# A change to a kernel

A Trainium2 kernel in raw Bass for eight cores. Each change is traced through the code before it is run; then its result is given, and at the end why.

## The inputs

From the reference program:

~~~python
D_MODEL = 2048
BATCH = 2
SEQ = 4096
DEPTH = 1
ROPE_THETA = 500000.0
EPS = 1e-6
A_GROUPS = 8
A_GROUP_DIM = 128
A_WIDTH = A_GROUPS * A_GROUP_DIM
CHUNK = 128
B_HEADS = 8
B_KV_HEADS = 2
B_HEAD_DIM = 128
B_WIDTH = B_HEADS * B_HEAD_DIM
IDX_HEADS = 16
IDX_DIM = 64
TOPK_MAX = 256
Q_BLOCK = 128
M_HEADS = 4
M_HEAD_DIM = 256
M_WIDTH = M_HEADS * M_HEAD_DIM
MEM_LEN = 256
SPLIT_SIZES = (
    A_WIDTH, A_WIDTH, A_WIDTH,
    B_WIDTH, B_KV_HEADS * B_HEAD_DIM, B_KV_HEADS * B_HEAD_DIM,
    B_WIDTH,
    IDX_HEADS * IDX_DIM, IDX_DIM, IDX_HEADS,
    M_WIDTH, M_WIDTH,
    D_MODEL, D_MODEL, D_MODEL,
)
D_IN = sum(SPLIT_SIZES)
SPLIT_OFFSETS = tuple(int(o) for o in np.cumsum(SPLIT_SIZES)[:-1])
def setup_inputs(seed: int = 0) -> dict:
    key = jax.random.key(seed)
    ks = jax.random.split(key, 24)
    f32 = jnp.float32
    nrm = lambda k, shape, scale: jax.random.normal(k, shape, f32) * scale
    L = DEPTH
    return {
        'x': jax.random.normal(ks[0], (BATCH, SEQ, D_MODEL), f32),
        'mem': jax.random.normal(ks[1], (BATCH, MEM_LEN, D_MODEL), f32),
        'positions': jnp.arange(SEQ, dtype=jnp.int32)[None, :]
                     + jax.random.randint(ks[2], (BATCH, 1), 0, 1024, dtype=jnp.int32),
        'norm_gain': 1.0 + nrm(ks[3], (L, D_MODEL), 0.01),
        'w_in': nrm(ks[4], (L, D_MODEL, D_IN), D_MODEL ** -0.5),
        'gmlp_ln_gain': 1.0 + nrm(ks[5], (L, A_WIDTH), 0.01),
        'gmlp_ln_bias': nrm(ks[6], (L, A_WIDTH), 0.01),
        'spatial_w': nrm(ks[7], (L, A_GROUPS, CHUNK, CHUNK), CHUNK ** -0.5),
        'spatial_b': 1.0 + nrm(ks[8], (L, A_GROUPS, CHUNK), 0.1),
        'w_branch_a': nrm(ks[9], (L, A_WIDTH, D_MODEL), A_WIDTH ** -0.5),
        'q_norm_gain': 1.0 + nrm(ks[10], (L, B_HEAD_DIM), 0.01),
        'k_norm_gain': 1.0 + nrm(ks[11], (L, B_HEAD_DIM), 0.01),
        'idx_k_ln_gain': 1.0 + nrm(ks[12], (L, IDX_DIM), 0.01),
        'idx_k_ln_bias': nrm(ks[13], (L, IDX_DIM), 0.01),
        'w_branch_b': nrm(ks[14], (L, B_WIDTH, D_MODEL), B_WIDTH ** -0.5),
        'mem_norm_gain': 1.0 + nrm(ks[15], (L, D_MODEL), 0.01),
        'w_mem_kv': nrm(ks[16], (L, D_MODEL, 2 * M_WIDTH), D_MODEL ** -0.5),
        'mem_q_norm_gain': 1.0 + nrm(ks[17], (L, M_HEAD_DIM), 0.01),
        'mem_k_norm_gain': 1.0 + nrm(ks[18], (L, M_HEAD_DIM), 0.01),
        'w_branch_m': nrm(ks[19], (L, M_WIDTH, D_MODEL), M_WIDTH ** -0.5),
        'w_out': nrm(ks[20], (L, D_MODEL, D_MODEL), D_MODEL ** -0.5),
    }
~~~

## The kernel

This version passes the check below. Parts that the changes do not touch are left out, as marked.

~~~python
import numpy as np
import concourse.bass as bass
import concourse.mybir as mybir
from concourse.bass_utils import run_bass_kernel_spmd
F32 = mybir.dt.float32
BF16 = mybir.dt.bfloat16
I32 = mybir.dt.int32
AF = mybir.ActivationFunctionType
ALU = mybir.AluOpType
AX = mybir.AxisListType
D = 2048
SEQ = 4096
NB = 8
NOWN = NB * 128
# ... lines 15 to 38 left out
    def mark(self, *event):
        self.n += self.step
        self.table[event] = self.n
        return self.sem
    def at(self, *event):
        return self.sem, self.table[event] if self.counted else self.table.get(event, 1)
# ... lines 45 to 54 left out
        before, self.tenant[bank] = self.tenant[bank], drained
# ... lines 56 to 59 left out
class Mem:
# ... lines 61 to 63 left out
    def tile(self, name, free, dtype):
# ... lines 65 to 73 left out
        elif len(free) == 3:
            ap = ap.rearrange("p (a b c) -> p a b c", a=free[0], b=free[1], c=free[2])
        return ap
class Prog:
# ... lines 78 to 84 left out
        self.DVE = self.counter("dve_done")
        self.POOL = self.counter("pool_done")
# ... lines 87 to 107 left out
    def declare(self):
        def di(name, shape, dt=F32):
            return self.nc.dram_tensor(name, list(shape), dt, kind="ExternalInput").ap()
# ... lines 111 to 130 left out
        self.iq_d = self.nc.dram_tensor("iq_rows", [NB, 128, 1024], BF16, kind="Internal").ap()
        self.q_d = self.nc.dram_tensor("q_rows", [NB, 128, 1024], BF16, kind="Internal").ap()
        self.y = self.nc.dram_tensor("y", [NOWN, D], F32, kind="ExternalOutput").ap()
    def plan(self):
        m = self.m = Mem(self.nc)
        self.psum = self.nc.alloc_psum_tensor("ps", [128, 8, 512], F32)
        self.ident = m.tile("ident", [128], BF16)
# ... lines 138 to 142 left out
        self.iwf = m.tile("iwf", [NB, 16], F32)
# ... lines 144 to 190 left out
        self.diag = [m.tile(f"diag{i}", [16, 128], BF16) for i in range(2)]
        self.relu = [m.tile(f"relu{i}", [2, 512], BF16) for i in range(2)]
# ... lines 193 to 214 left out
        self.qb.append(m.tile("qb1", [8, 128], BF16))
        self.zr = [m.tile(f"zr{i}", [512], BF16) for i in range(2)]
        zr_top = m.top
        self.relu.append(m.tile("relu2", [2, 512], BF16))
# ... lines 219 to 227 left out
        self.wbuf_late.append(m.tile("wl1", [16, 512], BF16))
# ... lines 229 to 239 left out
        self.vln = m.tile("vln", [NB, 1024], BF16)
# ... lines 241 to 254 left out
        self.sg.append(m.tile("sg2", [512], F32))
# ... lines 256 to 263 left out
        self.wbuf_late.append(m.tile("wl2", [16, 512], BF16))
# ... lines 265 to 270 left out
        self.wbuf_late.append(m.tile("wl3", [16, 512], BF16))
# ... lines 272 to 284 left out
        b, before = self.banks.take(name, drained)
# ... lines 286 to 303 left out
    def dve_const(self, e):
        e.memset(self.ones, 1.0).then_inc(self.DVE.mark("const", 0), 1)
        e.wait_ge(*self.POOL.at("const", 1))
        e.tensor_copy(out=self.ident, in_=self.identf).then_inc(self.DVE.mark("const", "all"), 1)
# ... lines 308 to 341 left out
    def pe_tr(self, e, t):
        e.wait_ge(*self.DVE.at("k", "xs", t))
        for half in range(2):
# ... lines 345 to 348 left out
            for c in range(8):
                kc = half * 8 + c
                i = e.transpose(out=pb[:, c * 128:(c + 1) * 128], in_=self.xs_of(t)[:, kc * 128:(kc + 1) * 128], identity=self.ident)
# ... lines 352 to 371 left out
    def pe_ktr(self, e, g):
        b, before = self.banks.take(("k", "ktr", g), (self.DVE, "k", "kT", g))
# ... lines 374 to 377 left out
        for h in range(2):
            for tt in range(4):
                i = e.transpose(out=pb[:, h * 512 + tt * 128:h * 512 + (tt + 1) * 128], in_=self.kn[g % 2][:, tt, h * 128:(h + 1) * 128], identity=self.ident)
        i.then_inc(self.PE.mark("k", "ktr", g), 1)
        b, before = self.banks.take(("k", "itr", g), (self.ACT, "k", "ikT", g))
# ... lines 383 to 386 left out
        for tt in range(4):
            i = e.transpose(out=pb[:, tt * 128:(tt + 1) * 128], in_=self.ikd[:, tt, :], identity=self.ident)
# ... lines 389 to 405 left out
    def act_keys(self, e, t):
# ... lines 407 to 411 left out
        if self.own(t):
            e.activation(out=self.iwf[:, t // 4, :], in_=ps[:, 320:336], func=AF.Copy, scale=float(0.25 * 0.125)).then_inc(self.ACT.mark("iw", t // 4), 1)
# ... lines 414 to 453 left out
    def dve_trig(self, e):
# ... lines 455 to 459 left out
        e.tensor_tensor(out=ang, in0=self.posf.unsqueeze(2).to_broadcast([128, 32, 24]), in1=self.row(R_INV).unsqueeze(1).to_broadcast([128, 32, 24]), op=ALU.mult).then_inc(self.DVE.mark("k", "tg", 0), 1)
        e.wait_ge(*self.DVE.at("k", "tg", 0))
        for which in range(2):
# ... lines 463 to 466 left out
            e.tensor_scalar(out=ki, in0=ang, scalar1=1.0 / (2 * PI), scalar2=None, op0=ALU.mult).then_inc(self.DVE.mark("k", "tg", 2 + which), 1)
# ... lines 468 to 470 left out
            e.scalar_tensor_tensor(out=rr, in0=kf, scalar=-2 * PI, in1=ang, op0=ALU.mult, op1=ALU.add).then_inc(self.DVE.mark("k", "tg", 6 + which), 1)
            e.wait_ge(*self.DVE.at("k", "tg", 6 + which))
            e.tensor_scalar(out=rr, in0=rr, scalar1=-PI, scalar2=PI, op0=ALU.max, op1=ALU.min).then_inc(self.DVE.mark("k", "ang", which), 1)
    def dve_xs(self, e, t):
# ... lines 475 to 482 left out
        e.scalar_tensor_tensor(out=self.xs_of(t), in0=self.x[t % 4], scalar=sm[:, 2:3], in1=self.gain, op0=ALU.mult, op1=ALU.mult).then_inc(self.DVE.mark("k", "xs", t), 1)
# ... lines 484 to 499 left out
    def dve_keys(self, e, t):
# ... lines 501 to 509 left out
        for h in range(2):
            e.scalar_tensor_tensor(out=self.kn[g % 2][:, tt, h * 128:(h + 1) * 128], in0=ps[:, h * 128:(h + 1) * 128], scalar=ks[:, 6 + h:7 + h], in1=self.row(R_GK), op0=ALU.mult, op1=ALU.mult).then_inc(self.DVE.mark("k", "kn", t, h), 1)
        e.tensor_scalar(out=self.ikc[g % 2][:, tt, :], in0=ps[:, 256:320], scalar1=ks[:, 0:1], scalar2=ks[:, 5:6], op0=ALU.subtract, op1=ALU.mult).then_inc(self.DVE.mark("k", "ikn", t), 1)
# ... lines 513 to 532 left out
    def pool_rope(self, e, ev, x1, x2, cos, sin, tmp, before):
# ... lines 534 to 536 left out
        e.tensor_tensor(out=a, in0=x1, in1=cos, op=ALU.mult).then_inc(self.POOL.mark(*ev, "r", 0), 1)
        e.tensor_tensor(out=b, in0=x2, in1=sin, op=ALU.mult).then_inc(self.POOL.mark(*ev, "r", 1), 1)
        e.tensor_tensor(out=c, in0=x2, in1=cos, op=ALU.mult).then_inc(self.POOL.mark(*ev, "r", 2), 1)
        e.tensor_tensor(out=d, in0=x1, in1=sin, op=ALU.mult).then_inc(self.POOL.mark(*ev, "r", 3), 1)
        e.wait_ge(*self.POOL.at(*ev, "r", 3))
        e.tensor_tensor(out=x1, in0=a, in1=b, op=ALU.subtract).then_inc(self.POOL.mark(*ev, "r", 4), 1)
        e.tensor_tensor(out=x2, in0=c, in1=d, op=ALU.add).then_inc(self.POOL.mark(*ev), 1)
    def pool_kv(self, e):
        e.wait_ge(*self.ACT.at("k", "trig", 1))
        e.wait_ge(*self.CONST.at("all"))
        for g in range(8):
            ts = slice(4 * g, 4 * g + 4)
            ikc = self.ikc[g % 2]
            e.wait_ge(*self.DVE.at("k", "ikn", 4 * g + 3))
            e.tensor_tensor(out=ikc, in0=ikc, in1=self.row(R_GIK).unsqueeze(1).to_broadcast([128, 4, 64]), op=ALU.mult).then_inc(self.POOL.mark("k", "ikg", g), 1)
            e.wait_ge(*self.POOL.at("k", "ikg", g))
            e.tensor_tensor(out=ikc, in0=ikc, in1=self.row(R_BIK).unsqueeze(1).to_broadcast([128, 4, 64]), op=ALU.add).then_inc(self.POOL.mark("k", "ikb", g), 1)
            kn = self.kn[g % 2].rearrange("p t (h d) -> p t h d", h=2)
            cosk = self.cos24[:, ts, 0:16].unsqueeze(2).to_broadcast([128, 4, 2, 16])
            sink = self.sin24[:, ts, 0:16].unsqueeze(2).to_broadcast([128, 4, 2, 16])
            tk = [r.rearrange("p (t h d) -> p t h d", t=4, h=2) for r in self.rt]
            self.pool_rope(e, ("k", "rope", g), kn[:, :, :, 0:16], kn[:, :, :, 16:32], cosk, sink, tk, ("k", "irope", g - 1) if g >= 1 else None)
            ti = [r[:, 0:32].rearrange("p (t d) -> p t d", t=4) for r in self.rt]
            self.pool_rope(e, ("k", "irope", g), ikc[:, :, 0:8], ikc[:, :, 8:16], self.cos24[:, ts, 16:24], self.sin24[:, ts, 16:24], ti, ("k", "rope", g))
            e.wait_ge(*self.POOL.at("k", "irope", g))
            if g >= 1:
                e.wait_ge(*self.PE.at("k", "itr", g - 1))
            e.tensor_copy(out=self.ikd.rearrange("p t (y d) -> p t y d", y=2), in_=ikc.unsqueeze(2).to_broadcast([128, 4, 2, 64])).then_inc(self.POOL.mark("k", "ikd", g), 1)
            if g == 4:
                self.pool_w(e, 0, self.w_in, O_IQ, 512, None)
            if g == 5:
                self.pool_w(e, 1, self.w_in, O_IQ + 512, 512, None)
    def q_where(self, u):
        return u // 8, u % 8, slice((u % 8) * 128, (u % 8 + 1) * 128)
    def pe_q(self, e):
        for u in range(32):
            ch, i, qs = self.q_where(u)
            if i == 0:
                e.wait_ge(*self.W[ch % 2].at("w", ch))
            drained = (self.ACT, "q", "n", u) if u < 16 else (self.DVE, "q", "n", u, 3)
            self.pe_proj(e, ("q", "raw", u), drained, lambda k: self.hT[:, k, qs], lambda k: self.wbuf[ch % 2][:, k, :])
            if u == 2:
                self.pe_ktr(e, 7)
            if u >= 2:
# ... lines 581 to 587 stand in the diff
        if before:
            e.wait_ge(*before[0].at(*before[1:]))
        e.wait_ge(*self.POOL.at("q", "rope", u))
        pb = self.bank_bf(b)
        for c in range(4):
            i = e.transpose(out=pb[:, c * 128:(c + 1) * 128], in_=self.qn[u % 4][:, c * 128:(c + 1) * 128], identity=self.ident)
        i.then_inc(self.PE.mark("q", "tr", u), 1)
    def act_q(self, e):
        for u in range(34):
            if u < 32:
                ch, i, qs = self.q_where(u)
                ps = self.bank(self.banks.of(("q", "raw", u)))
                e.wait_ge(*self.PE.at("q", "raw", u))
                if u < 16:
                    if u >= 4:
                        e.wait_ge(*self.PE.at("q", "tr", u - 4))
                    e.activation(out=self.qn[u % 4], in_=ps, func=AF.Copy).then_inc(self.ACT.mark("q", "n", u), 1)
                else:
                    ss = self.qss[u % 2]
                    if u >= 18:
                        e.wait_ge(*self.DVE.at("q", "n", u - 2, 3))
                    for h in range(4):
                        if h == 0:
                            e.wait_ge(*(self.ACT.at("q", "sq", u - 1, 3) if u > 16 else self.ACT.at("k", "ksq", 31, 1)))
                        else:
                            e.wait_ge(*self.ACT.at("q", "sq", u, h - 1))
                        e.activation(out=self.qsq, in_=ps[:, h * 128:(h + 1) * 128], func=AF.Square, scale=float(128 ** -0.5), accum_out=ss[:, h:h + 1]).then_inc(self.ACT.mark("q", "sq", u, h), 1)
                    e.wait_ge(*self.ACT.at("q", "sq", u, 3))
                    e.activation(out=ss[:, 4:8], in_=ss[:, 0:4], func=AF.Sqrt, bias=self.col(C_EPS), scale=1.0).then_inc(self.ACT.mark("q", "sd", u), 1)
            if u == 2:
                self.act_ikT(e, 7)
            if u == 4:
                self.act_sq(e, 32)
                self.act_sd(e, 32)
            if u in (6, 9):
                self.act_hT(e, 32 if u == 6 else 33)
            if u == 7:
                self.act_sq(e, 33)
# ... lines 626 to 631 stand in the diff
        pb = self.bank_bf(self.banks.of(("q", "tr", u)))
        e.wait_ge(*self.SPILL[u % 4].at(u - 4))
        e.activation(out=self.qst[u % 4], in_=pb[:, 0:512].rearrange("p (c t) -> p c t", c=4), func=AF.Copy).then_inc(self.ACT.mark("q", "T", u), 1)
    def dve_q(self, e):
        e.tensor_scalar(out=self.gqs, in0=self.row(R_GQ), scalar1=float(128 ** -0.5), scalar2=None, op0=ALU.mult).then_inc(self.DVE.mark("gqs"), 1)
        for u in range(2, 34):
            if u == 2:
                self.dve_kT(e, 7)
            if 16 <= u < 32:
                ps = self.bank(self.banks.of(("q", "raw", u)))
                ss = self.qss[u % 2]
                e.wait_ge(*self.ACT.at("q", "sd", u))
                e.reciprocal(out=ss[:, 8:12], in_=ss[:, 4:8]).then_inc(self.DVE.mark("q", "rs", u), 1)
                e.wait_ge(*self.DVE.at("q", "rs", u))
                e.wait_ge(*self.PE.at("q", "tr", u - 4))
                if u == 16:
                    e.wait_ge(*self.DVE.at("gqs"))
                for h in range(4):
                    e.scalar_tensor_tensor(out=self.qn[u % 4][:, h * 128:(h + 1) * 128], in0=ps[:, h * 128:(h + 1) * 128], scalar=ss[:, 8 + h:9 + h], in1=self.gqs, op0=ALU.mult, op1=ALU.mult).then_inc(self.DVE.mark("q", "n", u, h), 1)
            if u in (4, 7):
                self.dve_xs(e, 32 if u == 4 else 33)
            if u in (6, 9):
                self.dve_hT(e, 32 if u == 6 else 33)
            if u < 18:
                e.wait_ge(*self.PE.at("q", "tr", u - 2))
                if u >= 6:
                    e.wait_ge(*self.SPILL[(u - 2) % 4].at(u - 6))
                pb = self.bank_bf(self.banks.of(("q", "tr", u - 2)))
                e.tensor_copy(out=self.qst[(u - 2) % 4], in_=pb[:, 0:512].rearrange("p (c t) -> p c t", c=4)).then_inc(self.DVE.mark("q", "T", u - 2), 1)
    def sp_q(self, e):
        for u in range(32):
            ch, i, qs = self.q_where(u)
            e.wait_ge(*(self.DVE if u < 16 else self.ACT).at("q", "T", u))
            dst = (self.iq_d if u < 16 else self.q_d)[i, :, ch % 2 * 512:ch % 2 * 512 + 512]
            e.dma_start(out=dst, in_=self.qst[u % 4].rearrange("p c t -> p (c t)")).then_inc(self.SPILL[u % 4].mark(u), 16)
        for u in range(28, 32):
            e.wait_ge(*self.SPILL[u % 4].at(u))
    def pool_q(self, e):
        e.dma_start(out=self.cmnegb, in_=self.cmneg_d).then_inc(self.CM.mark("all"), 16)
        for u in range(32):
            ch, i, qs = self.q_where(u)
            if u in (2, 3):
                self.pool_fill_w(e, u - 2)
            if u in (8, 16):
                self.pool_w(e, ch + 1, self.w_in, O_BQ + (ch - 1) * 512, 512, ("q", "raw", u - 1))
            if u < 16:
                e.wait_ge(*self.ACT.at("q", "n", u))
                nh, hd, f0 = 8, 8, 16
            else:
                e.wait_ge(*self.DVE.at("q", "n", u, 3))
                nh, hd, f0 = 4, 16, 0
            qn = self.qn[u % 4].rearrange("p (h d) -> p h d", h=nh)
            cos = self.cos24[:, 4 * i, f0:f0 + hd].unsqueeze(1).to_broadcast([128, nh, hd])
# ... lines 685 to 690 stand in the diff
        return [(kvh, kt) for kvh in range(2) for kt in range(4 * (i + 1))]
    def idx_back(self, i, n, back):
        n -= back
        while n < 0 and i > 0:
            i -= 1
            n += 8 * (i + 1)
        return (i, n) if n >= 0 else None
    def att_back(self, i, n, back):
        n -= back
        while n < 0 and i > 0:
# ... lines 701 to 711 stand in the diff
        ticks = [("prod0", i, 0)]
        f, done = 0, []
        for n, (c, p) in enumerate(self.idx_steps(i)):
# ... lines 715 to 722 stand in the diff
                ticks.append(masks.pop(0))
            ticks += done
            done = []
            while f * steps < (n + 1 - first) * nu * 16:
                ticks += self.fill_ticks(u0 + f // 16, f % 16)
                if f % 16 == 15:
                    done = [ticks.pop()]
                f += 1
        return ticks + [("S", i, i)] + done
    def fill_ticks(self, u, k):
        ticks = [("fill", u, k)]
        if k == 15:
            if self.fill_load(u) != self.fill_load(u + 1) and self.fill_load(u) + 2 < 16:
                ticks.append(("wf", self.fill_load(u) + 2, 0))
            ticks.append(("filled", u, 0))
        return ticks
    def att_ticks(self, i):
        nt = 4 * (i + 1)
        ticks = [("logit0", i, 0)]
        for n in range(2 * nt):
            ticks.append(("att", i, n))
            if n == nt + 1:
# ... lines 745 to 752 stand in the diff
                u1 = u0 + 2 if i == NB - 2 else u0 + nu
                masks = self.mask_ticks(i)
                for f in range(32):
                    if f % 8 == 0 and masks:
                        order.append(masks.pop(0))
                    order += self.fill_ticks(u1 - 2 + f // 16, f % 16)
            order += self.att_ticks(i)
            if i == NB - 2:
                for f in range(32, 16 * (nu - 2)):
                    order += self.fill_ticks(u0 + f // 16, f % 16)
        return order
    def fill_where(self, u):
        if u < 16:
            return 0, u % 8, slice(u // 8 * 512, (u // 8 + 1) * 512)
        n = u % 16
        return u // 16, n // 2, slice((n % 2) * 512, (n % 2 + 1) * 512)
    def fill_load(self, u):
        return u // 2 if u < 16 else 8 + (u - 16) // 4
    def fill_last(self, q):
        return 2 * q + 1 if q < 8 else 16 + 4 * (q - 8) + 3
    def pool_fill_w(self, e, q):
        if q >= 2:
            e.wait_ge(*self.PE.at("fill", self.fill_last(q - 2)))
        else:
            e.wait_ge(*self.DVE.at("k", "xs", 31))
        col0 = O_BZ + q % 4 * 256 if q < 8 else O_AU + (q - 8) * 256 if q < 12 else O_AZ + (q - 12) * 256
        src = self.w_in.rearrange("(c p) n -> p c n", p=128)[:, :, col0:col0 + 256]
        e.dma_start(out=self.wf[q % 2], in_=src).then_inc(self.WF[q % 2].mark(q), 16)
    def pe_fill(self, e, u, k):
        kind, c, hs = self.fill_where(u)
        if k == 0:
            q = self.fill_load(u)
            if u == 0 or self.fill_load(u - 1) != q:
                e.wait_ge(*self.WF[q % 2].at(q))
            b, before = self.banks.take(("fill", u), (self.ACT, "filled", u), (5, 7)[u % 2])
            if before:
                e.wait_ge(*before[0].at(*before[1:]))
        wc = c % 2 * 128
        i = e.matmul(self.bank(self.banks.of(("fill", u))), lhsT=self.wf[self.fill_load(u) % 2][:, k, wc:wc + 128], rhs=self.hT[:, k, hs], start=(k == 0), stop=(k == 15))
        if k == 15:
            i.then_inc(self.PE.mark("fill", u), 1)
    def act_fill(self, e, u):
        kind, c, hs = self.fill_where(u)
        e.wait_ge(*self.PE.at("fill", u))
        if kind == 2 and u >= 34:
            e.wait_ge(*self.POOL.at("gated", u - 2))
        out = (self.BT[:, c, hs], self.AT[:, c, hs], self.zr[u % 2])[kind]
        e.activation(out=out, in_=self.bank(self.banks.of(("fill", u))), func=AF.Gelu if kind == 1 else AF.Silu).then_inc(self.ACT.mark("filled", u), 1)
    def pool_fill(self, e, u):
        kind, c, hs = self.fill_where(u)
        if kind == 2:
            e.wait_ge(*self.ACT.at("filled", u))
            e.tensor_tensor(out=self.AT[:, c, hs], in0=self.AT[:, c, hs], in1=self.zr[u % 2], op=ALU.mult).then_inc(self.POOL.mark("gated", u), 1)
    def sp_dsa(self, e):
        for i in range(NB + 2):
            if i < NB:
                if i >= 2:
                    e.wait_ge(*self.PE.at("masked", i - 2))
                e.dma_start(out=self.iqb[i % 2], in_=self.iq_d[i].rearrange("p (c t) -> p c t", c=8)).then_inc(self.IQ[i % 2].mark(i), 16)
            q = i if i < 2 else i - 2
            if i < 2 or q >= 2:
                if q >= 2:
                    e.wait_ge(*self.PE.at("sum", q - 2, 8 * (q - 1) - 1))
                e.dma_start(out=self.qb[q % 2], in_=self.q_d[q].rearrange("p (c t) -> p c t", c=8)).then_inc(self.Q[q % 2].mark(q), 16)
    def pe_prod(self, e, i, n):
        c, p = self.idx_steps(i)[n]
        b0 = n % 2 * 2
        for sub in range(2):
            b, before = self.banks.take(("prod", i, n, sub), (self.ACT, "relu", i, n), b0 + sub)
            if before:
                e.wait_ge(*before[0].at(*before[1:]))
        for sub in range(2):
            half = slice(sub * 64, (sub + 1) * 64)
            m = e.matmul(self.bank(b0 + sub), lhsT=self.iqb[i % 2][half, p, :], rhs=self.ikT[half, c * 512:(c + 1) * 512], start=True, stop=True)
        m.then_inc(self.PE.mark("prod", i, n), 1)
    def pe_idx(self, e, i, n):
        steps = self.idx_steps(i)
        c, p = steps[n]
        last = c == i
        if p == 0:
            b, before = self.banks.take(("score", i, c), (self.ACT, "S", i, c), (4, 6)[c % 2])
# ... lines 834 to 842 stand in the diff
        if p == 7 and last:
            e.wait_ge(*self.CM.at("all"))
            e.matmul(b, lhsT=self.ident, rhs=self.cmnegb, start=False, stop=True).then_inc(self.PE.mark("masked", i), 1)
    def act_relu(self, e, i, n):
        e.wait_ge(*self.PE.at("prod", i, n))
        back = self.idx_back(i, n, 3)
        if back:
            e.wait_ge(*self.PE.at("wsum", *back))
        b0 = n % 2 * 2
        e.activation(out=self.relu_of(i, n), in_=self.psum[:, b0:b0 + 2, :], func=AF.Relu).then_inc(self.ACT.mark("relu", i, n), 1)
    def relu_of(self, i, n):
        return self.relu[(4 * i * (i + 1) + n) % 3]
    def act_score(self, e, i, c):
        if i >= 2:
# ... lines 857 to 872 stand in the diff
            e.wait_ge(*DVE.at("lm", i))
            e.tensor_tensor(out=self.lmin, in0=self.lmin, in1=Sv, op=ALU.add).then_inc(DVE.mark("lm2", i), 1)
            e.wait_ge(*DVE.at("lm2", i))
            e.tensor_reduce(out=lo0, in_=self.lmin, axis=AX.X, op=ALU.min).then_inc(DVE.mark("lo", i), 1)
        else:
            e.tensor_reduce(out=self.gmax, in_=Sv.rearrange("p (j g) -> p g j", g=TOPK), axis=AX.X, op=ALU.max).then_inc(DVE.mark("gmax", i), 1)
            e.wait_ge(*DVE.at("gmax", i))
            e.tensor_reduce(out=hi0, in_=self.gmax, axis=AX.X, op=ALU.max).then_inc(DVE.mark("hi", i), 1)
            e.tensor_reduce(out=lo0, in_=self.gmax, axis=AX.X, op=ALU.min).then_inc(DVE.mark("lo", i), 1)
        e.wait_ge(*DVE.at("lo", i))
        e.tensor_tensor(out=tmp, in0=lo0, in1=lo0, op=ALU.mult).then_inc(DVE.mark("b1", i), 1)
        e.wait_ge(*DVE.at("b1", i))
        e.scalar_tensor_tensor(out=tmp, in0=hi0, scalar=hi0, in1=tmp, op0=ALU.mult, op1=ALU.add).then_inc(DVE.mark("b2", i), 1)
        e.wait_ge(*DVE.at("b2", i))
        e.tensor_scalar(out=tmp, in0=tmp, scalar1=1.0, scalar2=-1.0e-4, op0=ALU.add, op1=ALU.mult).then_inc(DVE.mark("b3", i), 1)
        e.wait_ge(*DVE.at("b3", i))
        e.tensor_tensor(out=lo0, in0=lo0, in1=tmp, op=ALU.add).then_inc(DVE.mark("b4", i), 1)
        e.wait_ge(*DVE.at("b4", i))
        e.tensor_tensor(out=tmp, in0=hi0, in1=lo0, op=ALU.subtract).then_inc(DVE.mark("b5", i), 1)
        e.wait_ge(*DVE.at("b5", i))
        e.tensor_scalar(out=tmp, in0=tmp, scalar1=1.0e-6, scalar2=None, op0=ALU.add).then_inc(DVE.mark("b6", i), 1)
        e.wait_ge(*DVE.at("b6", i))
        e.tensor_scalar(out=self.wtab, in0=self.pow2, scalar1=tmp, scalar2=None, op0=ALU.mult).then_inc(DVE.mark("b7", i), 1)
        e.wait_ge(*DVE.at("b7", i))
        e.tensor_tensor(out=mid, in0=lo0, in1=self.wtab[:, 0:1], op=ALU.add).then_inc(DVE.mark("mid", i, -1), 1)
        for k in range(NIT):
            e.wait_ge(*DVE.at("mid", i, k - 1))
            e.tensor_scalar(out=self.junkb[:, 0:nk], in0=Sv, scalar1=mid, scalar2=0.0, op0=ALU.is_ge, op1=ALU.add, accum_out=cnt).then_inc(DVE.mark("cnt", i, k), 1)
            e.wait_ge(*DVE.at("cnt", i, k))
            e.tensor_scalar(out=tmp, in0=cnt, scalar1=TOPK - 0.5, scalar2=self.wtab[:, k:k + 1], op0=ALU.is_ge, op1=ALU.mult).then_inc(DVE.mark("up", i, k), 1)
            e.wait_ge(*DVE.at("up", i, k))
            e.scalar_tensor_tensor(out=mid, in0=tmp, scalar=self.wtab[:, k + 1:k + 2], in1=mid, op0=ALU.subtract, op1=ALU.add).then_inc(DVE.mark("mid", i, k), 1)
        e.wait_ge(*DVE.at("mid", i, NIT - 1))
        e.tensor_tensor(out=thr, in0=mid, in1=self.wtab[:, NIT:NIT + 1], op=ALU.subtract).then_inc(DVE.mark("thr", i), 1)
        e.wait_ge(*DVE.at("thr", i))
        nt = 4 * (i + 1)
        n8s = [min(8, nt - c8 * 8) for c8 in range((nt + 7) // 8)]
        for c8 in range(len(n8s) + 1):
            if c8 < len(n8s):
# ... lines 912 to 914 left out
                e.tensor_scalar(out=self.negc[c8 % 2][:, 0:n8 * 128], in0=S[:, c8 * 1024:c8 * 1024 + n8 * 128], scalar1=thr, scalar2=-30000.0, op0=ALU.is_lt, op1=ALU.mult).then_inc(DVE.mark("negc", i, c8), 1)
            if c8 >= 1:
                d, n8 = c8 - 1, n8s[c8 - 1]
                e.wait_ge(*self.PE.at("mT", i, d))
                if i >= 1 and d == 0:
                    e.wait_ge(*self.PE.at("sum", i - 1, 8 * i - 1))
                pb = self.bank_bf(self.banks.of(("mT", i, d)))
                e.tensor_copy(out=self.negmT[:, d * 8:d * 8 + n8, :], in_=pb[:, 0:n8 * 128].rearrange("p (c t) -> p c t", c=n8)).then_inc(DVE.mark("negmT", i, d), 1)
    def pe_mask(self, e, i, c8):
        n8 = min(8, 4 * (i + 1) - c8 * 8)
        b, before = self.banks.take(("mT", i, c8), (self.DVE, "negmT", i, c8), (6, 7 if i < NB - 2 else 4)[c8 % 2])
# ... lines 926 to 929 left out
        for t8 in range(n8):
            m = e.transpose(out=pb[:, t8 * 128:(t8 + 1) * 128], in_=self.negc[c8 % 2][:, t8 * 128:(t8 + 1) * 128], identity=self.ident)
        m.then_inc(self.PE.mark("mT", i, c8), 1)
    def pe_logit(self, e, i, n):
        kvh, kt = self.att_steps(i)[n]
        b, before = self.banks.take(("logit", i, n), (self.ACT, "P", i, n), n % 4)
# ... lines 936 to 938 left out
        e.matmul(lg4, lhsT=self.kT[:, kvh, kt * 128:(kt + 1) * 128], rhs=self.qb[i % 2][:, 4 * kvh:4 * kvh + 4, :], start=True, stop=False)
        e.wait_ge(*self.DVE.at("negmT", i, kt // 8))
        e.matmul(lg4, lhsT=self.ident, rhs=self.negmT[:, kt, :].unsqueeze(1).to_broadcast([128, 4, 128]), start=False, stop=True).then_inc(self.PE.mark("logit", i, n), 1)
    def pe_att(self, e, i, n):
        nt = 4 * (i + 1)
        kvh, kt = self.att_steps(i)[n]
        if kt == 0:
            for name, bank in (("o", (7, 5)[kvh]), ("os", (4, 6)[kvh])):
                b, before = self.banks.take((name, i, kvh), (self.ACT, name, i, kvh), bank)
                if before:
                    e.wait_ge(*before[0].at(*before[1:]))
        e.wait_ge(*self.ACT.at("P", i, n))
        if n + 4 < 2 * nt:
            self.pe_logit(e, i, n + 4)
        e.matmul(self.bank((7, 5)[kvh]), lhsT=self.Vt[:, kt, kvh * 128:(kvh + 1) * 128], rhs=self.Pb[n % 4], start=(kt == 0), stop=(kt == nt - 1))
        e.matmul(self.bank((4, 6)[kvh]), lhsT=self.ones, rhs=self.Pb[n % 4], start=(kt == 0), stop=(kt == nt - 1)).then_inc(self.PE.mark("sum", i, n), 1)
    def act_p(self, e, i, n):
        e.wait_ge(*self.PE.at("logit", i, n))
        back = self.att_back(i, n, 4)
        if back:
            e.wait_ge(*self.PE.at("sum", *back))
        e.activation(out=self.Pb[n % 4], in_=self.bank(self.banks.of(("logit", i, n))), func=AF.Exp).then_inc(self.ACT.mark("P", i, n), 1)
    def act_fin(self, e, i, kvh):
        e.wait_ge(*self.PE.at("sum", i, 4 * (i + 1) * (kvh + 1) - 1))
        if i + kvh >= 1:
            e.wait_ge(*self.POOL.at("BT", *((i, 0) if kvh else (i - 1, 1))))
        e.activation(out=self.osb, in_=self.bank((7, 5)[kvh]), func=AF.Copy).then_inc(self.ACT.mark("o", i, kvh), 1)
        e.activation(out=self.rsum, in_=self.bank((4, 6)[kvh]), func=AF.Ln).then_inc(self.ACT.mark("os", i, kvh), 1)
        e.wait_ge(*self.ACT.at("os", i, kvh))
        e.activation(out=self.rsum, in_=self.rsum, func=AF.Exp, scale=-1.0).then_inc(self.ACT.mark("rs", i, kvh), 1)
    def pool_fin(self, e, i, kvh):
        e.wait_ge(*self.ACT.at("rs", i, kvh))
        e.tensor_tensor(out=self.osb, in0=self.osb, in1=self.rsum, op=ALU.mult).then_inc(self.POOL.mark("on", i, kvh), 1)
        e.wait_ge(*self.POOL.at("on", i, kvh))
        e.wait_ge(*self.ACT.at("filled", 7 if i < 4 else 15))
        four = lambda ap: ap.rearrange("p (h t) -> p h t", h=4)
        bt = self.BT[:, 4 * kvh:4 * kvh + 4, i * 128:(i + 1) * 128]
        e.tensor_tensor(out=bt, in0=four(self.osb), in1=bt, op=ALU.mult).then_inc(self.POOL.mark("BT", i, kvh), 1)
    def pe_dsa(self, e):
# ... lines 978 to 984 stand in the diff
                self.pe_idx(e, i, n)
            elif kind == "mask":
                self.pe_mask(e, i, n)
            elif kind == "fill":
                self.pe_fill(e, i, n)
            elif kind == "logit0":
                e.wait_ge(*self.Q[i % 2].at(i))
                for m in range(4):
                    self.pe_logit(e, i, m)
            elif kind == "att":
                self.pe_att(e, i, n)
    def act_dsa(self, e):
        for kind, i, n in self.dsa_order():
            if kind == "idx":
                self.act_relu(e, i, n)
            elif kind == "S":
                self.act_score(e, i, n)
            elif kind == "att":
                self.act_p(e, i, n)
            elif kind == "fin":
                self.act_fin(e, i, n)
# ... lines 1006 to 1018 stand in the diff
            elif kind == "wf":
                self.pool_fill_w(e, i)
            elif kind == "mask" and i == NB - 1 and n == 0:
                self.pool_weight(e, "km", 0)
                self.pool_weight(e, "vm", 0)
    def weights(self):
        w = {}
        w["km", 0] = (0, self.w_mkv, 0, ("fill", 47))
        w["vm", 0] = (1, self.w_mkv, 1024, ("masked", 7))
        w["mq", 0] = (2, self.w_in, O_MQ, ("sum", 7, 63))
        w["km", 1] = (0, self.w_mkv, 512, ("km", "raw", 1, 1))
        w["vm", 1] = (1, self.w_mkv, 1536, ("vm", 0, 1))
        w["mq", 1] = (0, self.w_in, O_MQ + 512, ("km", "raw", 3, 1))
        w["mz", 0] = (1, self.w_in, O_MZ, ("vm", 1, 1))
        w["mz", 1] = (2, self.w_in, O_MZ + 512, ("mq", "raw", 3, 1))
        w["av", 0] = (0, self.w_in, O_AV, ("mq", "raw", 7, 1))
        w["av", 1] = (1, self.w_in, O_AV + 512, ("M", "z", 7))
        for q in range(12):
            col = (O_GB, O_GM, O_GA)[q % 3] + q // 3 * 512
            free = ("y", 8 * (q - 2) + 7) if q >= 3 else (("M", "z", 15), ("A", "v", 7, 0), ("A", "v", 7, 1))[q]
            w["g", q] = (2 if q == 0 else (q + 1) % 2, self.w_in, col, free)
        for q in range(4):
            w["out", q] = ((3, 1, 0, 3)[q], self.w_out, q * 512, (None, ("y", 87), ("y", 95), ("out", 7))[q])
        return w
    def pool_weight(self, e, *name):
        slot, dram, col0, free = self.weights()[name]
        if free is not None:
            e.wait_ge(*self.PE.at(*free))
        src = dram.rearrange("(c p) n -> p c n", p=128)[:, :, col0:col0 + 512]
        e.dma_start(out=self.wbuf_late[slot], in_=src).then_inc(self.WL[slot].mark(*name), 16)
    def w_buf(self, *name):
        return self.wbuf_late[self.weights()[name][0]]
    def pe_weight(self, e, *name):
        e.wait_ge(*self.WL[self.weights()[name][0]].at(*name))
    def gate_where(self, n):
        return n // 8, n // 2, slice((n % 2) * 512, (n % 2 + 1) * 512)
    def gate_on_vector(self, n):
        return (n // 2 % 4 + n % 2) % 2 == 0
# ... lines 1057 to 1069 left out
    def dve_gate_unit(self, e, site, XT, n, after=None):
        if self.gate_on_vector(n):
# ... lines 1072 to 1075 left out
            e.tensor_tensor(out=XT[:, c, hs], in0=XT[:, c, hs], in1=self.zr[n % 4], op=ALU.mult).then_inc(self.DVE.mark(site, "gated", n), 1)
    def pool_gate_unit(self, e, site, XT, n, after=None):
        if not self.gate_on_vector(n):
# ... lines 1079 to 1082 left out
            e.tensor_tensor(out=XT[:, c, hs], in0=XT[:, c, hs], in1=self.zr[n % 4], op=ALU.mult).then_inc(self.POOL.mark(site, "gated", n), 1)
# ... lines 1084 to 1091 left out
        b, before = self.banks.take((site, "ss", u), (self.ACT, site, "ln", u))
# ... lines 1093 to 1116 left out
    def dve_mnorm(self, e, site, u):
        n = self.norm_width(site)
        e.wait_ge(*self.ACT.at(site, "rstd", u))
        for dc in range(2):
            dst = self.kmT[:, 2 * u + dc, :] if site == "km" else self.mqT[:, 2 * (u // 2) + dc, self.half_of(u)]
            gain = self.col(C_GMK0 + dc) if site == "km" else self.gms[:, dc:dc + 1]
            e.scalar_tensor_tensor(out=dst, in0=self.bank(self.banks.of((site, "raw", u, dc)))[:, 0:n], scalar=gain, in1=self.msd[u % 2][:, 0:n], op0=ALU.mult, op1=ALU.mult).then_inc(self.DVE.mark(site, "n", u, dc), 1)
# ... lines 1124 to 1157 left out
        b, before = self.banks.take(("ms", u), (self.ACT, "mln", u))
# ... lines 1159 to 1249 left out
    def dve_mem(self, e):
        e.tensor_scalar(out=self.gms[:, 0:2], in0=self.col(C_GMQ0, 2), scalar1=float(256 ** -0.5), scalar2=None, op0=ALU.mult).then_inc(self.DVE.mark("gms"), 1)
# ... lines 1252 to 1254 left out
        for u in range(8):
            for dc in range(2):
                e.wait_ge(*self.PE.at("mo", u, dc))
                e.wait_ge(*self.ACT.at("mrs", u))
                e.tensor_tensor(out=self.MT[:, 2 * (u // 2) + dc, self.half_of(u)], in0=self.bank(self.banks.of(("mo", u, dc))), in1=self.msd[u % 2], op=ALU.mult).then_inc(self.DVE.mark("MT", u, dc), 1)
# ... lines 1260 to 1272 left out
    def sp_gmlp(self, e):
        e.wait_ge(*self.PE.at("sum", NB - 1, 8 * NB - 1))
# ... lines 1275 to 1278 left out
    def pool_gmlp(self, e):
# ... lines 1280 to 1283 left out
        for i in range(NB):
            t1 = self.vt[i % 3]
            e.wait_ge(*self.DVE.at("vn", i))
            e.tensor_tensor(out=t1, in0=t1, in1=self.lng, op=ALU.mult).then_inc(self.POOL.mark("vg", i), 1)
# ... lines 1288 to 1292 left out
    def pe_gmlp(self, e):
        for i in range(NB):
# ... lines 1295 to 1311 left out
    def act_gmlp(self, e):
        for i in range(NB):
# ... lines 1314 to 1321 left out
    def dve_gmlp(self, e):
        e.wait_ge(*self.POOL.at("tril"))
        e.tensor_copy(out=self.wsT, in_=self.wsf).then_inc(self.DVE.mark("wsT"), 1)
        for i in range(NB):
# ... lines 1326 to 1336 left out
            e.tensor_scalar(out=self.vt[i % 3], in0=self.gv, scalar1=sm[:, 12:13], scalar2=sm[:, 15:16], op0=ALU.subtract, op1=ALU.mult).then_inc(self.DVE.mark("vn", i), 1)
            if i >= 2:
                self.dve_sg(e, i - 2)
    def dve_sg(self, e, i):
# ... lines 1341 to 1344 left out
        for gh in range(2):
# ... lines 1346 to 1349 left out
            e.tensor_tensor(out=self.AT[:, gh * 4:(gh + 1) * 4, qs], in0=t1.rearrange("p (g t) -> p g t", g=4), in1=self.AT[:, gh * 4:(gh + 1) * 4, qs], op=ALU.mult).then_inc(self.DVE.mark("sgu", i, gh), 1)
# ... lines 1351 to 1377 left out
    def pe_merge(self, e):
        for n in range(96):
# ... lines 1380 to 1384 left out
            if n == 0:
                e.wait_ge(*self.POOL.at("BT", NB - 1, 1))
# ... lines 1387 to 1398 left out
    def act_merge(self, e):
        for n in range(96):
            e.wait_ge(*self.PE.at("g", n))
            if n == 0:
                e.wait_ge(*self.DVE.at("vn", NB - 1))
# ... lines 1404 to 1406 left out
    def dve_merge(self, e):
        for n in range(96):
# ... lines 1409 to 1419 left out
            e.tensor_tensor(out=dst, in0=self.bank(self.banks.of(("y", n))), in1=self.sg[n % 3], op=ALU.mult).then_inc(self.DVE.mark("gy", n), 1)
            if n == 1:
                self.dve_sg(e, 7)
    def out_where(self, n):
        dch, i = n // NB, n % NB
# ... lines 1425 to 1528 left out
def _get_prog():
    if not _PROG:
        _PROG.append(build_program())
    return _PROG[0]
def make_in_maps(x, mem, positions, norm_gain, w_in, gmlp_ln_gain, gmlp_ln_bias, spatial_w, spatial_b, w_branch_a,
# ... lines 1534 to 1558 left out
    for c in range(8):
        b, j = c // 4, c % 4
        own = np.concatenate([np.arange((j + 4 * i) * 128, (j + 4 * i + 1) * 128) for i in range(NB)])
        tiles = [[4 * i + j] + [4 * i + q for q in range(4) if q != j] for i in range(NB)]
        order = np.concatenate([np.arange(t * 128, (t + 1) * 128) for grp in tiles for t in grp])
        cm = np.zeros((128, 4, 128), np.float32)
        for n, q in enumerate(tiles[0]):
            if q > j:
                cm[:, n, :] = NEG
            elif q == j:
                cm[:, n, :] = np.where(tt[None, :] <= tt[:, None], 0.0, NEG)
        m = dict(shared)
        m["xall"] = np.ascontiguousarray(x[b][order])
        m["xown"] = np.ascontiguousarray(x[b][own])
        m["pos"] = np.ascontiguousarray(positions[b][order].reshape(32, 128).T)
        m["memx"] = mem[b]
        m["cmneg"] = cm.reshape(128, 512)
        in_maps.append(m)
    return in_maps
def kernel(**inputs):
# ... lines 1579 to 1582 left out
    for c in range(8):
        b, j = c // 4, c % 4
        yc = np.asarray(res.results[c]["y"])
        for i in range(NB):
# ... lines 1587 to 1589 left out
~~~

## The check

Each version is built for the chip and then run in the instruction-level simulator with its race detector on. The run must end, and the outputs must be finite and agree with the reference within bounds. A version can fail by a data race, a semaphore race, a deadlock, NaN or inf, wrong values, a read of memory that it has not written, or a refusal by the build. The simulator fills memory that was never written with NaN and refuses most reads of bytes that still belong to an earlier tile.

## Change 1, to the kernel above

~~~diff
--- before.py
+++ after.py
@@ -581,7 +581,11 @@
                 self.pe_qtr(e, u - 2)
             if u in (6, 9):
                 self.pe_tr(e, 32 if u == 6 else 33)
-        self.pe_qtr(e, 30)
+        for u in range(self.QFILL):
+            for k in range(16):
+                self.pe_fill(e, u, k)
+            if u == 1:
+                self.pe_qtr(e, 30)
         self.pe_qtr(e, 31)
     def pe_qtr(self, e, u):
         b, before = self.banks.take(("q", "tr", u), (self.DVE, "q", "T", u) if u < 16 else (self.ACT, "q", "T", u))
@@ -626,6 +630,8 @@
                 self.act_sd(e, 33)
             if u >= 18:
                 self.act_qT(e, u - 2)
+        for u in range(self.QFILL):
+            self.act_fill(e, u)
     def act_qT(self, e, u):
         ch, i, qs = self.q_where(u)
         e.wait_ge(*self.PE.at("q", "tr", u))
@@ -685,6 +691,7 @@
             sin = self.sin24[:, 4 * i, f0:f0 + hd].unsqueeze(1).to_broadcast([128, nh, hd])
             tmp = [r[:, u % 2 * 64:u % 2 * 64 + 64].rearrange("p (h d) -> p h d", h=nh) for r in self.rt]
             self.pool_rope(e, ("q", "rope", u), qn[:, :, 0:hd], qn[:, :, hd:2 * hd], cos, sin, tmp, ("q", "rope", u - 2) if u >= 2 else ("k", "ikd", 7))
+        self.pool_fill_w(e, 2)
     def idx_steps(self, i):
         return [(c, p) for c in range(i + 1) for p in range(8)]
     def att_steps(self, i):
@@ -701,11 +708,12 @@
             i -= 1
             n += 8 * (i + 1)
         return (i, n) if n >= 0 else None
-    FILL = (2, 4, 2, 2, 3, 4, 4, 4, 23)
+    QFILL = 3
+    FILL = (0, 3, 2, 2, 3, 4, 4, 4, 23)
     def mask_ticks(self, i):
         return [("mask", i, c8) for c8 in range((4 * (i + 1) + 7) // 8)]
     def idx_ticks(self, i):
-        u0, nu = sum(self.FILL[:i]), self.FILL[i]
+        u0, nu = self.QFILL + sum(self.FILL[:i]), self.FILL[i]
         masks = self.mask_ticks(i - 2) if i >= 2 else []
         first = 8 if i >= 2 else 0
         steps = 8 * (i + 1) - first
@@ -715,8 +723,6 @@
             ticks.append(("idx", i, n))
             if p == 1 and c > 0:
                 ticks.append(("S", i, c - 1))
-            if n == 8 and i < NB - 1:
-                ticks.append(("diag", i + 1, 0))
             if n == 0 and i >= 3:
                 ticks.append(("fin", i - 3, 1))
             if p % 2 == 1 and masks:
@@ -745,8 +751,8 @@
                 ticks.append(("fin", i, 0))
         return ticks + ([("fin", i, 1)] if i + 3 >= NB else [])
     def dsa_order(self):
-        order = [("diag", 0, 0), ("diag", 1, 0)] + self.idx_ticks(0) + self.idx_ticks(1)
-        u0, nu = sum(self.FILL[:NB]), self.FILL[NB]
+        order = self.idx_ticks(0) + self.idx_ticks(1)
+        u0, nu = self.QFILL + sum(self.FILL[:NB]), self.FILL[NB]
         for i in range(NB):
             order += self.idx_ticks(i + 2) if i + 2 < NB else []
             if i >= NB - 2:
@@ -834,9 +840,11 @@
             if before:
                 e.wait_ge(*before[0].at(*before[1:]))
         b = self.bank(self.banks.of(("score", i, c)))
-        e.wait_ge(*self.ACT.at("relu", i, n))
-        if n + 2 < len(steps):
-            self.pe_prod(e, i, n + 2)
+        if n % 2 == 0:
+            e.wait_ge(*self.ACT.at("relu", i, n + 1))
+            if n + 2 < len(steps):
+                self.pe_prod(e, i, n + 2)
+                self.pe_prod(e, i, n + 3)
         for sub in range(2):
             m = e.matmul(b, lhsT=self.diag[i % 2][:, 2 * p + sub, :], rhs=self.relu_of(i, n)[:, sub, :], start=(p + sub == 0), stop=(p == 7 and sub == 1 and not last))
         m.then_inc(self.PE.mark("wsum", i, n), 1)
@@ -857,16 +865,18 @@
             e.wait_ge(*self.DVE.at("negc", i - 2, (4 * (i - 1) + 7) // 8 - 1))
         e.wait_ge(*(self.PE.at("masked", i) if c == i else self.PE.at("wsum", i, 8 * c + 7)))
         e.activation(out=self.Sb[i % 2][:, c * 512:(c + 1) * 512], in_=self.bank(self.banks.of(("score", i, c))), func=AF.Copy).then_inc(self.ACT.mark("S", i, c), 1)
-    def pool_diag(self, e, i):
+    def dve_diag(self, e, i):
         if i >= 2:
             e.wait_ge(*self.PE.at("masked", i - 2))
-        e.tensor_tensor(out=self.diag[i % 2], in0=self.ident.unsqueeze(1).to_broadcast([128, 16, 128]), in1=self.iwf[:, i, :].unsqueeze(2).to_broadcast([128, 16, 128]), op=ALU.mult).then_inc(self.POOL.mark("diag", i), 1)
+        e.tensor_tensor(out=self.diag[i % 2], in0=self.ident.unsqueeze(1).to_broadcast([128, 16, 128]), in1=self.iwf[:, i, :].unsqueeze(2).to_broadcast([128, 16, 128]), op=ALU.mult).then_inc(self.DVE.mark("diag", i), 1)
     def dve_bis(self, e, i):
         S, nk = self.Sb[i % 2], 512 * (i + 1)
         Sv = S[:, 0:nk]
         hi0, lo0, mid, cnt, tmp, thr = (self.bis[:, j:j + 1] for j in range(6))
         DVE = self.DVE
         e.wait_ge(*self.ACT.at("S", i, i))
+        if i + 2 < NB:
+            self.dve_diag(e, i + 2)
         if i == 0:
             e.tensor_reduce(out=hi0, in_=Sv, axis=AX.X, op=ALU.max).then_inc(DVE.mark("hi", i), 1)
             e.tensor_scalar(out=self.lmin, in0=Sv, scalar1=-1.0e29, scalar2=2.0e30, op0=ALU.is_lt, op1=ALU.mult).then_inc(DVE.mark("lm", i), 1)
@@ -978,7 +988,7 @@
         for kind, i, n in self.dsa_order():
             if kind == "prod0":
                 e.wait_ge(*self.IQ[i % 2].at(i))
-                e.wait_ge(*self.POOL.at("diag", i))
+                e.wait_ge(*self.DVE.at("diag", i))
                 self.pe_prod(e, i, 0)
                 self.pe_prod(e, i, 1)
             elif kind == "idx":
@@ -1006,13 +1016,13 @@
             elif kind == "filled":
                 self.act_fill(e, i)
     def dve_dsa(self, e):
+        self.dve_diag(e, 0)
+        self.dve_diag(e, 1)
         for i in range(NB):
             self.dve_bis(e, i)
     def pool_dsa(self, e):
         for kind, i, n in self.dsa_order():
-            if kind == "diag":
-                self.pool_diag(e, i)
-            elif kind == "fin":
+            if kind == "fin":
                 self.pool_fin(e, i, n)
             elif kind == "filled":
                 self.pool_fill(e, i)
~~~

### Trace

1. The diff, in order.
- `pe_q` tail: fill units 0 to 2 (`QFILL`) are put before `pe_qtr(31)`, with `pe_qtr(30)` after unit 1. Touches banks 5, 7, 5, `wf`, `hT`, the PE counter.
- `act_q` tail: `act_fill(0..2)` after the loop. Writes `BT`, marks ACT `("filled", u)`.
- `pool_q` tail: `pool_fill_w(e, 2)` into `wf[0]`, counted on `WF[0]`.
- `FILL` becomes (0, 3, ...) and `u0` gains `QFILL` in `idx_ticks` and `dsa_order`.
- The `diag` ticks go.
- `pe_idx`: one wait on `relu(i, n+1)` per even n, then two products, banks 0 to 3.
- `pool_diag` becomes `dve_diag`, called in `dve_dsa` and `dve_bis`. Buffer `diag[i % 2]`, DVE counter. `pe_dsa` waits on DVE.

2. `pe_q` tail, loop run by hand. u=0: `pe_fill(0, 0..15)`. `fill_load(0)` is 0, and the wait is `self.WF[0].at(0)`. The bank is `(5, 7)[0 % 2]` = 5, with drain event `(ACT, "filled", 0)`. u=1: same load, bank 7, drain event `(ACT, "filled", 1)`. Then `pe_qtr(30)`. u=2: `fill_load(2)` is 1, so it waits on `WF[1].at(1)`; the bank is `(5, 7)[0]` = 5 again, drain event `(ACT, "filled", 2)`. Then `pe_qtr(31)`.
The weights are there: `pool_q` calls `pool_fill_w(e, 0)` at u=2 and `pool_fill_w(e, 1)` at u=3, whose waits are DVE `("k", "xs", 31)`. No cycle arises from the weights.

3. Question: who frees bank 5 for fill 2? The printed line in `take` is `before, self.tenant[bank] = self.tenant[bank], drained`, so fill 0 left `(ACT, "filled", 0)` as tenant of bank 5. `pe_fill(2, 0)` then runs `e.wait_ge(*before[0].at(*before[1:]))`, a PE wait for ACT to reach the mark of `filled 0`.

4. ACT's order. `act_q` runs `for u in range(34)`. At u=32, `if u >= 18: self.act_qT(e, u - 2)` calls `act_qT(30)`; at u=33 it calls `act_qT(31)`. Only after the loop do `act_fill(0)`, `act_fill(1)` and `act_fill(2)` follow. `act_qT(31)` begins with `e.wait_ge(*self.PE.at("q", "tr", u))` with u=31. The ACT marks grow with its program order, so `filled 0` carries a value above that of `("q", "T", 31)`. The ScalarE queue is strict FIFO by the Trainium skill's PSUM page, so `act_fill(0)` cannot step round a wait in front of it.

5. PE's order. The mark `("q", "tr", 31)` is made in `pe_qtr(31)`, whose transposes are placed after all three fill units. The skill's TensorE page says that matmuls start and complete in program order and that only LDWEIGHTS is pulled ahead; a transpose is a matmul and stays behind the wait of fill 2. The chain is:
- PE stands before fill 2's first matmul, waiting for `filled 0`.
- ACT stands at `act_qT(31)`, waiting for `tr 31`.
- `tr 31` lies behind fill 2 on PE, and `filled 0` lies behind `act_qT(31)` on ACT.
This is a cycle of two engines, independent of timing.

6. Question: can `pe_qtr(30)` change the tenant of bank 5 in between and break the cycle? Its `take` has no bank argument, and the choice of bank lies in lines left out. Case a: it picks a bank other than 5; fill 0 stays tenant and step 5 holds. Case b: it picks bank 5. Then its own `before` is `(ACT, "filled", 0)`, PE waits in `pe_qtr(30)`, and ACT at u=32 waits in `act_qT(30)` for `("q", "tr", 30)`, which is behind that wait. This is also a cycle, one step sooner. If it picked bank 7, `filled 1` gives the same block. No choice escapes.

7. Question: is `filled 0` signalled anywhere else earlier? `act_dsa` handles `"filled"` ticks, but these start after `act_q`, and with `u0 = self.QFILL + ...` the first is unit 3. So nothing marks `filled 0` sooner.

8. `pool_fill_w(2)` at the end of `pool_q`: it waits on `self.PE.at("fill", 1)`, `fill_last(0)` being 1. Fill 1 is issued before the stuck point, so this wait is met. The `wf` tick for load 2 was emitted at unit 1's end, which is no longer in the ticks; unit 3 emits load 3, since `fill_load(3)` is 1, `fill_load(4)` is 2 and 1+2 is 3. Each load is issued once.

9. `FILL` sums: 3+0+3+2+2+3+4+4+4+23 = 48; before, 2+4+2+2+3+4+4+4+23 = 48. At i=2 both give `u0` = 6. For i=1, 16 steps carry 48 matmuls, three per step, so no two units end in one step and `done = [ticks.pop()]` loses none. For i=0, `f * steps < 0` is false at once. Closed.

10. `pe_idx` in pairs. Ticks 0 to 3: `prod0` issues products 0 and 1; n=0 waits relu 1, then issues 2 into banks 0, 1 and 3 into banks 2, 3, both drained by relu 0 and 1; n=1 waits nothing, covered by the cumulative count. In the last pair `n + 2 < len(steps)` fails, and the length 8(i+1) is even, so n+3 never runs past the end. Could ACT need something PE issues after tick n, before relu n+1? `act_relu(n+1)` needs wsum n-2, already issued. Ticks between an even n and n+1 are `fin` (i-3, 1) at n=0, whose sums were issued in `att_ticks(i-3)`, and delayed `filled` ticks of a unit whose last matmul stands before tick n. The `S` ticks follow p=1 or, for the last chunk, p=7, each an odd n. No cycle here.

11. `dve_diag`. Operands are SBUF, bf16 and fp32, legal on VectorE. `iwf` comes from ACT `("iw", ...)`; `dve_q` has waited ACT `("q", "sd", 31)` by then, a later mark on ACT than the `act_keys` ones. `ident` was marked in `dve_const`, long finished by semaphore chains. For `diag(i+2)`, the wait `PE.at("masked", i)` precedes the overwrite, and `masked` is the last reader of slot i % 2 in order. `prod0` of i+2 needs `dve_bis(i)` begun, hence `dve_bis(i-1)` ended; its masks are in `idx_ticks(i+1)`, and the `sum` of i-2 in `att_ticks(i-2)`, both before `idx_ticks(i+2)`. Closed.

12. Weighing. The single fault is the PE/ACT cycle of steps 3 to 6: fill 2 wants bank 5 back before `tr 31` is issued, while ACT drains bank 5 only after copying `tr 31`. It is certain on every schedule and comes before any of the indexing phase runs. The forecast is a deadlock, with the unseen bank choice for `pe_qtr(30)` only shifting where PE stops.

Verdict before the run: it deadlocks (chance of passing: 3 in 100).

### Result

The version deadlocked.

~~~text
DeadlockException: Deadlock detected!
simulate(): machine quiescent with 5 timeline(s) still parked — deadlock:
  Core 0: PE waits for ACT, ACT waits for PE.
  Core 0: PE is stuck at I-2900 (EventSemaphore, just before kernel.py:797): act_done (Sem101) is 359 and must be >= 361. ACT I-13224 (Activation, kernel.py:640) would add 1, but comes 2 instructions after I-13222, where ACT is stuck; 928 more instructions would add to it.
  Core 0: ACT is stuck at I-13222 (EventSemaphore, just before kernel.py:640): pe_done (Sem100) is 213 and must be >= 215. PE I-2916 (Matmult, kernel.py:797) would add 1, but comes 16 instructions after I-2900, where PE is stuck; 1578 more instructions would add to it.
  Core 0: PL is stuck at I-19184 (EventSemaphore, just before kernel.py:786): stage_done (Sem104) is 2 and must be >= 5. ACT I-13231 (Drain, just before kernel.py:860) would add 1, but comes 9 instructions after I-13222, where ACT is stuck; 7 more instructions would add to it.
  Core 0: SP is stuck at I-19752 (EventSemaphore, just before kernel.py:672): act_done (Sem101) is 359 and must be >= 360. ACT I-13224 (Activation, kernel.py:640) would add 1, but comes 2 instructions after I-13222, where ACT is stuck; 928 more instructions would add to it.
  Core 0: DVE is stuck at I-16741 (EventSemaphore, just before kernel.py:871): stage_done (Sem104) is 2 and must be >= 5. PL I-19327 (Drain, just before kernel.py:1058) would add 1, but comes 143 instructions after I-19184, where PL is stuck; 7 more instructions would add to it.
~~~

## Trying a fix

Step 5 found this cycle. PE's 361 is `filled 0`, wanted by fill 2; ACT's 360 is `("q", "T", 31)`; its awaited PE 215 is `tr 31`, one mark after fill 2. PE at 213 has passed `tr 30`. Draining all three fills before `act_qT(31)` keeps the change's PE order.

~~~diff
--- before.py
+++ after.py
@@ -629,8 +629,9 @@
                 self.act_sq(e, 33)
                 self.act_sd(e, 33)
+            if u == 33:
+                for f in range(self.QFILL):
+                    self.act_fill(e, f)
             if u >= 18:
                 self.act_qT(e, u - 2)
-        for u in range(self.QFILL):
-            self.act_fill(e, u)
     def act_qT(self, e, u):
         ch, i, qs = self.q_where(u)
~~~

ACT now drains fills 0 to 2 after `act_qT(30)` and before `act_qT(31)`. Each drain waits only for a fill that PE issues ahead of `tr 31`, so fill 2 obtains bank 5, and `tr 31` may take any bank. The counts follow the new order. The remaining risk is that `BT` or `wf` likely shares bytes with something still live in this phase, since the memory plan is left out, or that a later phase holds a hidden fault. Chance of passing: 77 in 100.

The patched version passed the check.

The run confirms that draining the three fills ahead of `act_qT(31)` ends the deadlock; the patched version was not run on a chip. The patch cures the fault and keeps the order of `pe_q`. It gives up only an early place for the copy of `tr 31`, whose transposes stand behind fill 2 anyway. Another place is `pe_q`, with `pe_qtr(31)` before unit 2, though that rests on the unseen bank choice.

## Why change 1 failed

The rule comes from the code: a bank's new tenant waits for the old one's drain, and each engine runs its list in order. Before the change the fills stood in `pe_dsa` and their drains in `act_dsa`, both after `tr 31` and its copy, so no fill waited across them.

A chip would hang too: the Trainium skill's page on debugging hangs lists unsatisfiable semaphore waits as a cause (not run).

The trace in hindsight. Steps 3 to 5 decided it, and the message bears them out.

Step 6 rested on the left-out bank choice; the result settles case a, with neither 5 nor 7, since PE passed `pe_qtr(30)` and reached fill 2.

Step 10 is false in "Ticks between an even n and n+1 are `fin` (i-3, 1) at n=0 … and delayed `filled` ticks": `fill` and `wf` ticks lie there too, three `fill` per step at i=1; no cycle follows, and the patched version passed with them.

Step 11 is false in "`masked` is the last reader of slot i % 2": that matmul reads `ident` and `cmnegb`. The last reader of `diag` is the final `wsum` matmul, which PE order puts before it.

To carry over. When matmul groups that reuse a PSUM bank, or their drains, are moved, check that the engine draining the bank's old tenant reaches that drain before any wait on work the PE issues after the reuse.
